# A change to a kernel

A Trainium2 kernel in raw Bass. Each change is traced through the code before it is run; then its result is given, and at the end why.

## The inputs

From the reference program:

~~~python
D_MODEL = 1024
BATCH = 1
SEQ = 256
DEPTH = 2
HGRN_HEADS = 8
HGRN_EXPAND = 128
HGRN_VDIM = 128
HGRN_KEY_WIDTH = HGRN_HEADS * HGRN_EXPAND
HGRN_VAL_WIDTH = HGRN_HEADS * HGRN_VDIM
HGRN_SCALE = HGRN_EXPAND ** -0.5
CHUNK = 64
F_MIN = 1e-6
CONV_CH = D_MODEL
CONV_K = 3
D_FF = 2816
N_EXPERTS = 8
TOP_K = 2
EPS = 1e-6
N_DENSE = (DEPTH + 1) // 2
N_MOE = DEPTH // 2
IN_SPLITS = (HGRN_KEY_WIDTH, HGRN_KEY_WIDTH, HGRN_VAL_WIDTH, HGRN_VAL_WIDTH,
             CONV_CH, CONV_CH, CONV_CH, D_MODEL, D_MODEL)
IN_WIDTH = sum(IN_SPLITS)
HEAD_DIM = 64
ROT_DIM = HEAD_DIM // 4
ROPE_THETA = 500000.0
Q_BLOCK = 128
NEG = -1e30
PLE_DIM = 256
DA_HEADS = 4
DA_QK = DA_HEADS * 2 * HEAD_DIM
DA_VDIM = 2 * HEAD_DIM
DA_WIDTH = DA_HEADS * DA_VDIM
DSA_HEADS = 8
DSA_WIDTH = DSA_HEADS * HEAD_DIM
IDX_HEADS = 8
IDX_DIM = 64
DSA_TOPK_MAX = 256
NSA_GROUPS = 2
NSA_HPG = 4
NSA_HEADS = NSA_GROUPS * NSA_HPG
NSA_WIDTH = NSA_HEADS * HEAD_DIM
KV_C = NSA_GROUPS * HEAD_DIM
CMP_LEN = 32
def setup_inputs(seed=0):
    out = dict(first_inputs(seed))
    for name, value in second_inputs(seed + 1).items():
        if name != "x":
            out[name + "_2"] = value
    return out
def setup_inputs(seed=0):
    import zlib
    import numpy as np
    out = dict(_drawn_inputs(seed))
    spreads = {}
    factors = {'lower_bounds': 4.711,
     'norm_g_2': 3.622,
     'diff_lambda_2': 3.309,
     'diff_subln_g_2': 8.0,
     'cmp_pe_k_2': 8.0,
     'cmp_pe_v_2': 4.64,
     'ple_norm_g_2': 70.36,
     'final_norm_g_2': 22.705}
    for name, (base, spread) in spreads.items():
        noise = np.random.default_rng([zlib.crc32(name.encode()), seed]).standard_normal(out[name].shape)
        drawn = base * np.exp(spread * noise) if base else spread * noise
        out[name] = __import__('jax').numpy.asarray(drawn.astype(out[name].dtype))
    for name, factor in factors.items():
        out[name] = (out[name] * factor).astype(out[name].dtype)
    return out
~~~

## The kernel

This version passes the check below. Parts that the changes do not touch are left out, as marked.

~~~python
import math
from contextlib import ExitStack
import numpy as np
import concourse.bass as bass
from concourse import mybir
F32 = mybir.dt.float32
I32 = mybir.dt.int32
ALU = mybir.AluOpType
ACT = mybir.ActivationFunctionType
AX_X = mybir.AxisListType.X
P = 128
T = 256
TH = T // P
D = 1024
KD = D // P
W = 512
# ... lines 17 to 27 left out
CH = 64
# ... lines 29 to 56 left out
Z_COLS = 5600
# ... lines 58 to 63 left out
Z_ORDER = (6, 7, 8, 9, 0, 1, 4, 5, 3, 10, 2)
# ... lines 65 to 162 left out
UP = order_of_ups()
SPLIT_UP = {key: n for n, key in enumerate(key for key in UP if key[0] not in "sq")}
# ... lines 165 to 169 left out
class Pages:
    def __init__(self):
        self.slot, self.land, self.free, self.top, self.top_free, self.part, self.split = [], [], [], [], [], [], []
        self.first = {}
# ... lines 174 to 177 left out
    def phase(self, name, count, split=True, slots=NP, tops=tuple(range(TOPS)), whole=(), turn=0):
        n0 = len(self.slot)
        self.first[name] = n0
# ... lines 181 to 213 left out
def build(nc, A, out):
    ctx = ExitStack()
    with ctx:
        def sb(name, shape, dt=F32):
            return ctx.enter_context(nc.sbuf_tensor(name, shape, dt))[:]
        def sem(name):
            return ctx.enter_context(nc.semaphore(name))
# ... lines 221 to 230 left out
        htok, hT_top = sb_parts("htok", [P, TH, D], [("hT_top", [P, TH, KD, P])])
# ... lines 232 to 274 left out
        plg = area(3072, TH, D)
        squared = area(21760, D)
# ... lines 277 to 329 left out
        frow = rt[:].rearrange("p n d -> p (n d)")
        router = sb("router", [P, KD, EXPERTS])
        st = sb("st", [P, 16])
        nst = sb("nst", [P, 24])
        eps = nst[:, 23:24]
# ... lines 335 to 352 left out
        psG = ctx.enter_context(nc.psum_tensor("psG", [P, 2, 2, 512], F32))
        psX = ctx.enter_context(nc.psum_tensor("psX", [P, 4, 512], F32))
        PG = pages_of_program()
        landed = [sem(f"landed{p}") for p in range(SLOTS)]
        S = {n: sem(n) for n in NAMES.split()}
# ... lines 358 to 405 left out
        def stat(n):
            return n - (n > 4)
        def x_count(n, k):
            return 3 * (n - 1) + k + 1
# ... lines 410 to 439 left out
        def _(sp):
            count = [0]
            def small(dst, src):
                sp.dma_start(dst, src).then_inc(params, 16)
                count[0] += 1
            def load(n, src, cols, pitch=None):
                p = PG.slot[n]
                if PG.free[n]:
                    sp.wait_ge(used, PG.free[n])
                dst = raw(p).rearrange("p (a b) -> p a b", b=pitch or cols)
                sp.dma_start(dst[:, 0:src.shape[1], 0:cols], src).then_inc(landed[p], 16)
# ... lines 451 to 483 left out
            def experts():
                sp.wait_ge(S["which_on"], 1)
                before = broad = quarter = None
                for j in range(BROAD):
                    before = broad
                    broad = weights(number(which_i[0:1, RANK[j]:RANK[j] + 1]))
                    if j == WIDE:
                        sp.wait_ge(S["which_on"], 2)
# ... lines 492 to 525 left out
            def small_loads():
# ... lines 527 to 529 left out
                sp.dma_start(vector_rows[80:128, :], A["conv_w"].rearrange("l j (k p) -> (l j k) p", p=P)).then_inc(S["vectors_in"], 16)
# ... lines 531 to 557 left out
            def second_layer(l):
                w = A["w_in_2"][l]
                n = PG.first["in2", l]
                for i, t in enumerate(Z_ORDER):
                    project(n + 2 * i, w, W * t, min(W, Z_COLS - W * t))
                    if i == 4:
                        if l:
                            sp.wait_ge(S["cmp_sb"], 5 * l)
                            sp.wait_ge(S["av_read"], N_UNITS * l)
                        else:
                            sp.wait_ge(S["x_ready"], x_count(4, 2))
                        for g in range(2):
                            sp.dma_start(w2k[:, 64 * g:64 * g + 64], A["cmp_w2_k_2"][l]).then_inc(S["cmp_in"], 16)
                        for m, name in enumerate(("cmp_pe_k_2", "cmp_pe_v_2")):
                            sp.dma_start(pcT[16 * m:16 * m + 16, 0, :],
                                         A[name][l].rearrange("(a r) d -> a (r d)", r=2)).then_inc(S["cmp_in"], 16)
                        sp.dma_start(w2v[:], A["cmp_w2_v_2"][l]).then_inc(S["cmp_in"], 16)
# ... lines 575 to 583 left out
                load(PG.first["ple", l], rows(A["w_ple_2"][l]), D)
                for t in range(2):
                    project(PG.first["pleg", l] + 2 * t, A["w_ple_gate_2"][l], W * t)
            for h, name in enumerate(("x_in", "x_in_2")):
                sp.dma_start(x[:, h, :], A["x"][0, P * h:P * h + P, :]).then_inc(S[name], 16)
            first_layer(0)
            first_layer(1)
# ... lines 591 to 597 stand in the diff
        def _(pe):
            tiles = [0]
            def page(n):
                pe.wait_ge(landed[PG.slot[n]], PG.land[n])
                return PG.slot[n]
            def at_work(count, to):
                for n in range(count):
                    pe.matmul(to, ident_r, bc(ident_r.unsqueeze(1), 4, P), start=True, stop=True)
            def norm_T(n, h):
                for g in range(2):
                    pe.wait_ge(S["h_scaled"], 4 * n + 2 * h + g + 1)
                    for k in range(4):
                        mm = pe.transpose(psX[:, 2 * h + g, P * k:P * k + P], htok[:, h, W * g + P * k:W * g + P * k + P], ident)
                    mm.then_inc(S["hT_psum"], 1)
# ... lines 612 to 614 left out
            def three(dst, left, right, start, stop):
                for n, (a, c) in enumerate(((0, 0), (0, 1), (1, 0))):
                    mm = pe.matmul(dst, left[a], right[c], start=start and n == 0, stop=stop and n == 2)
# ... lines 618 to 624 left out
            def by_passes(banks, page_n, n, norm):
                for left, right in ((0, 0), (1, 0), (0, 1)):
                    if right:
                        pe.wait_ge(S["hT_parted"], part_of_h(norm, 2 + n))
                    elif not left:
                        pe.wait_ge(S["hT_topped"], part_of_h(norm, 2 + n))
                    w = both(page_n, W)[1] if left else upper_part(page_n, W)
                    for c in range(4):
                        for kk in range(4):
                            at = 4 * n + kk
                            mm = pe.matmul(two(banks[:, c // 2, T * (c % 2):T * (c % 2) + T]), w[:, kk, P * c:P * c + P], hTp[right][:, :, at, :],
                                           start=at == 0 and c % 2 == 0 and left == right == 0, stop=at == KD - 1 and c % 2 == 1 and right == 1)
                return mm
            def product_of_parts(b, n0, feature_major, cols, mid=None, norm=None):
                for n in range(2):
                    if norm is not None:
                        mm = by_passes(psG[:, b], n0 + n, n, norm)
# ... lines 642 to 645 left out
                    w = both(n0 + n, W)
# ... lines 647 to 653 left out
                            else:
                                mm = three(psG[:, b, c, 0:cols], [v[:, c, at, :] for v in hTp],
                                           [v[:, kk, 0:cols] for v in w], at == 0, at == KD - 1)
# ... lines 657 to 663 stand in the diff
                            pe.wait_ge(S["hT_parted" if left else "hT_topped"], part_of_h(norm, 2 * h + g))
# ... lines 665 to 677 stand in the diff
                def column(c, n, w):
                    for kk in range(4):
                        at = 4 * n + kk
                        mm = three(psG[:, b, c // 2, T * (c % 2):T * (c % 2) + T], [v[:, kk, P * c:P * c + P] for v in w],
                                   [v[:, at, :] for v in right], at == 0 and (half is not None or c % 2 == 0),
                                   at == KD - 1 and (half is not None or c % 2 == 1))
                    return mm
                if half:
                    w = [both(n0 + n, W) for n in range(2)]
# ... lines 687 to 694 left out
                for n in range(2):
                    w = both(n0 + n, W)
# ... lines 697 to 701 left out
            def run_parts(n, count, feature_major, widths=None, after=None):
                for t in range(count):
                    free_banks(tiles[0] + t)
                    product_of_parts((tiles[0] + t) % 2, n + 2 * t, feature_major, widths[t] if widths else W)
                    if after:
                        after(t)
                tiles[0] += count
            def residual(l, n, left, norm, flip):
                w = [None] * 4
                for h in range(TH):
                    for t in range(2):
                        for kk in range(KD):
# ... lines 714 to 718 left out
                            mm = three(psG[:, h ^ flip, t, :], [v[:, kk, P * h:P * h + P] for v in left],
# ... lines 720 to 722 left out
                        elif t:
                            mm.then_inc(S["half_done"], 1)
                        if h and t == 0:
                            norm_T(norm, 0)
# ... lines 727 to 778 left out
            def feed_forward():
# ... lines 780 to 793 left out
                def up_first():
                    for h in range(TH):
                        for part in range(2):
                            for g in range(2):
                                for left, right in ((0, 0), (0, 1), (1, 0)):
                                    pe.wait_ge(S["hT_parted" if left else "hT_topped"], part_of_h(1, 2 * h + g))
# ... lines 800 to 837 left out
                outcome(STEPS - 1, 0, 1, w[1]).then_inc(S["half_done"], 1)
                outcome(STEPS - 2, 1, 0, w[0])
                outcome(STEPS - 1, 1, 0, w[1]).then_inc(S["half_done"], 1)
# ... lines 841 to 865 left out
            def experts():
# ... lines 867 to 1002 left out
                def up_tile(j, c):
# ... lines 1004 to 1009 left out
                    for part in range(2):
                        if wide and part:
                            bank(1, "m_hid", UP["t", WIDE, c] + 1)
                        for g in range(KD // per):
# ... lines 1014 to 1024 left out
                            if wide:
                                if g == 0:
                                    aside = bank(2, "m_part", SPLIT_UP["n", c] + 1) if part == 0 else bank(3, "m_top", UP["q", c] + 1)
# ... lines 1028 to 1190 left out
                at_work(5, psG[:, 0, 0, :])
# ... lines 1192 to 1196 left out
                for p in range(DENSE):
# ... lines 1198 to 1212 left out
                    elif p < DENSE - 1:
# ... lines 1214 to 1217 left out
            def bank_free(l, i):
# ... lines 1219 to 1221 left out
                elif j >= 18:
                    pe.wait_ge(S["proj_read"], 5 * l + j - 17)
                elif j >= 0:
# ... lines 1225 to 1234 left out
            def behind(l, i):
                if i == 15:
                    keys_by_token(l, 1)
                if i == 17:
                    outputs(l, 0)
            def first_layer(l):
# ... lines 1241 to 1246 stand in the diff
                        pe.wait_ge(S["consts"], N_CONSTS)
                        pe.wait_ge(S["first_in"], 16)
                        pe.wait_ge(S["vectors_in"], 16 * N_VECTORS)
                        pe.transpose(psX[:, 0, 0:P], vector_rows, ident).then_inc(S["vectors_T"], 1)
# ... lines 1251 to 1254 left out
                    product_of_parts(i % 2, n + 2 * i, not 4 <= t < 8, W, mid=lambda: within(l, i),
                                     norm=None if i else 0)
                    behind(l, i)
# ... lines 1258 to 1275 left out
            def first_tile_by_tokens(n0):
                passes = ((0, 0, 0, 0), (0, 0, 0, 1), (0, 0, 1, 0), (0, 1, 0, 0), (0, 1, 1, 0), (1, 0, 0, 0), (1, 0, 0, 1), (1, 0, 1, 0),
                          (0, 1, 0, 1), (1, 1, 0, 0), (1, 1, 1, 0), (1, 1, 0, 1))
                for n, (h, g, left, right) in enumerate(passes):
                    if n == 3:
                        norm_T(2, 1)
                    pe.wait_ge(S["hT_parted" if left else "hT_topped"], part_of_h(2, 2 * h + g))
                    w = both(n0 + g, W)[1] if right else upper_part(n0 + g, W)
                    for kk in range(4):
                        mm = pe.matmul(psG[:, 0, h, :], hTp[left][:, h, 4 * g + kk, :], w[:, kk, :],
                                       start=g == kk == left == right == 0, stop=g == right == 1 and kk == 3)
# ... lines 1287 to 1452 left out
            def compress_out(l):
# ... lines 1454 to 1456 left out
                for g in range(2):
                    mm = pe.matmul(cmp_v[:, g, :], hidc[:, g, :], w2v[:], start=True, stop=True)
# ... lines 1459 to 1465 stand in the diff
                tiles[0] += 1
                run_parts(PG.first["in2", l] + 2, 10, False, [min(W, Z_COLS - W * t) for t in Z_ORDER[1:]],
                          after=lambda i: groups_after(l, i + 1))
# ... lines 1469 to 1490 left out
                base = tiles[0]
                pe.wait_ge(S["gates_evac"], 12 * (l + 1))
                for b in range(3):
                    pe.wait_ge(S["bT_parted"], 3 * l + (1, 3, 3)[b])
                    for t in range(2):
                        n = 2 * b + t
                        free_banks(base + n)
# ... lines 1498 to 1508 left out
                    if b == 1:
                        pe.wait_ge(S["p_in"], 16 * (l + 1))
                        for k in range(2):
                            for h in range(TH):
                                mm = pe.transpose(psX[:, 0, T * k + P * h:T * k + P * h + P], PL[:, h, P * k:P * k + P], ident)
# ... lines 1514 to 1516 left out
                norm = 5 + 2 * l
                residual(2 + l, PG.first["out2", l], up_parts, norm, 0)
                w = both(PG.first["ple", l], D)
                for h in range(TH):
                    if h:
                        norm_T(norm, 1)
                    for t in range(2):
                        for k in range(2):
                            mm = three(psG[:, h, t, :], [v[:, k, P * h:P * h + P] for v in pT_parts],
                                       [v[:, k, W * t:W * t + W] for v in w], k == 0, k == 1)
# ... lines 1527 to 1536 stand in the diff
            second_layer(1)
        @block.scalar
        def _(act):
            tiles = [0]
            def do(dst, src, func, name, **kw):
                act.activation(dst, src, func, **kw).then_inc(S[name], 1)
            def top(n, cols=W):
# ... lines 1544 to 1546 left out
                    act.wait_ge(used, PG.top_free[n])
                do(part_of_page(top_of(PG.top[n]), cols), part_of_page(raw(p), cols), ACT.Copy, "topped")
            def prime():
# ... lines 1550 to 1556 stand in the diff
                do(htok[:, h, cols], x[:, h, cols], ACT.Square, "squares", accum_out=nst[:, k:k + 1])
# ... lines 1558 to 1564 stand in the diff
                for g in range(2):
                    act.wait_ge(S["hT_ready"], 4 * n + 2 * h + g + 1)
                    f = slice(4 * g, 4 * g + 4)
                    do((x_top if n == 3 else hT_top)[:, h, f, :], hT[:, h, f, :], ACT.Copy, "hT_topped")
            def norm(n, turned=True, between=None, behind_half=None):
                prime()
                squares(n, 0)
                deviation(n, 0)
                squares(n, 1)
# ... lines 1574 to 1577 left out
                squares(n, 2)
                deviation(n, 1)
# ... lines 1580 to 1583 left out
            def gated_norm(l):
                n = 6 + 2 * l
                prime()
                squares(n, 0)
                deviation(n, 0)
                act.activation(nst[:, 21:22], eps, ACT.Sigmoid)
                act.wait_ge(used, PG.first["pleg", l] + 4)
                do(plg[:, 1, W:D], psX[:, 3, :], ACT.Sigmoid, "ple_gate")
# ... lines 1592 to 1602 stand in the diff
                prime()
                for h in range(TH):
                    act.wait_ge(S["x_ready"], x_count(4, 2 * h))
                    do(squared, x[:, h, :], ACT.Square, "row_squares", accum_out=nst[:, 9 + h:10 + h])
                    act.wait_ge(S["row_on"], 2 * h + 1)
                    act.wait_ge(S["row_squares"], 2 * h + 1)
                    do(squared, htok[:, h, :], ACT.Square, "row_squares", accum_out=nst[:, 11 + h:12 + h])
                    act.wait_ge(S["row_squares"], 2 * h + 2)
                    act.wait_ge(S["row_on"], 2 * h + 2)
                    do(nst[:, 15 + h:16 + h], nst[:, 11 + h:12 + h], ACT.Sqrt, "row_dev", scale=1.0 / D, bias=nst[:, 13 + h:14 + h])
                    do(nst[:, 17 + h:18 + h], nst[:, 9 + h:10 + h], ACT.Sqrt, "row_dev", scale=1.0 / D, bias=eps)
# ... lines 1614 to 1617 left out
            def read_parts(n, count, dst, more, func=ACT.Copy, widths=None, after=None):
                for t in range(count):
                    for k in (2 * t + 2, 2 * t + 3):
                        if k < 2 * count or more:
                            top(n + k, cols=widths[k // 2] if widths and k < 2 * count else W)
# ... lines 1623 to 1625 left out
                    if after:
                        after(tiles[0] + t)
# ... lines 1628 to 1645 left out
            def squares_of_outputs(l, g):
                act.wait_ge(S["o_psum"], 2 * l + g + 1)
                act.wait_ge(S["sub_var"], 2 * l + g)
                do(o_sq, pair_of_banks(g), ACT.Square, "o_squares")
# ... lines 1650 to 1662 left out
            def behind(l, i):
                z_f = zF[:, 8:16, :]
                if i == 0 and l == 0:
                    lower_bounds()
                if i == l + 1:
                    act.wait_ge(S["z_act"], 15 * l + 2)
                    do(hd(bF), z_f, ACT.Sigmoid, "f_sig")
                    do(z_f, z_f, ACT.Sigmoid, "z_sig", scale=-1.0)
                if i == l + 2:
                    act.wait_ge(S["f_ready"], l + 1)
                    do(bF, bF, ACT.Ln, "log_f")
                if i == l + 3:
                    act.wait_ge(S["z_act"], 15 * l + 4)
                    do(hd(bQ), w_q, ACT.Sigmoid, "q_sig")
                if i in (5, 7, 9, 11):
                    exp_keys(l, (i - 5) // 2)
                if i == l + 8:
                    act.wait_ge(S["z_dve"], 4 * l + 2)
                    for k in range(KD):
                        do(w_y[:, k, :], w_b[:, k, :], ACT.Copy, "tap_on", scale=cw[:, l, 2, k:k + 1])
                if i == 12:
                    act.wait_ge(S["z_act"], 14 * l + 10)
                    g = zT[:, :, 1024:2048]
                    do(g, g, ACT.Silu, "silu_g")
                if i == 13:
                    act.wait_ge(S["scores_on"], NSUB * l + NSUB)
                    act.activation(bF, bC, ACT.Exp)
                    act.activation(eL, hc(bC)[:, :, CH - 1], ACT.Exp)
                    act.wait_ge(S["shifted_l"], l + 1)
                    do(bK, bK, ACT.Exp, "exp_l")
                if i == 14:
                    act.wait_ge(S["conv_ready"], l + 1)
                    do(c_top, w_y, ACT.Copy, "c_topped")
                if i == 15:
                    for g in range(TH):
                        act.wait_ge(S["klt_psum"], 2 * l + g + 1)
                        do(klt[:, g, :], pair_of_banks(1 - g), ACT.Copy, "klt_sb")
# ... lines 1700 to 1714 left out
            def experts():
                n0 = PG.first["experts"]
# ... lines 1717 to 1774 left out
                def top_outcome(j):
# ... lines 1776 to 1779 left out
                    for q in range(2):
                        do(y_parts[j % 2][0][:, W * q:W * q + W], psX[:, 2 * (j % 2) + q, :], ACT.Copy, "m_ytop",
                           scale=gslot[:, j:j + 1])
# ... lines 1783 to 1833 left out
                def wide_tile():
                    aside = psG[:, 0, 1, :]
# ... lines 1836 to 1902 left out
            def first_layer(l):
# ... lines 1904 to 1941 left out
                if l:
                    act.dma_start(grow, A["norm_ffn"][1:2, :].to_broadcast([P, D])).then_inc(S["grow_in"], 16)
# ... lines 1944 to 1970 left out
            def after_tile(l, i):
                if i == 3:
                    turn_read(l, 0, T_IQ, 4, SCALE)
                if i == 5:
                    turn_read(l, 1, T_CQ, 4, SCALE)
                    turn_read(l, 2, T_CR, 4, SCALE)
                    turn_read(l, 4, T_IK, 4)
                if i == 7:
                    turn_read(l, 5, T_AQ, 4, SCALE)
                    turn_read(l, 6, T_AK, 4)
                if i == 9:
                    turn_read(l, 7, T_BQ, 4, SCALE)
                    turn_read(l, 8, T_KW + 1, 2)
                    do(peT[:], score_bank(8, 1)[:, 0:32], ACT.Copy, "qT_evac")
                    if l:
                        act.wait_ge(S["rope_on"], 8)
                        row("final_norm_g_2")
                    act.wait_ge(S["tile_evac"], tiles[0] + 10)
                    for col in (A_G, B_G, C_G):
                        do(zt[:, :, col:col + W], zt[:, :, col:col + W], ACT.Silu, "branch_gates")
                    do(bgs[:], zt[:, :, C_BG:C_BG + 24], ACT.Sigmoid, "branch_gates")
                    index_relu(l, 0)
                    index_relu(l, 1)
                    top(PG.first["merge", l])
# ... lines 1995 to 2022 left out
            def squares_of_maps(l, n):
                _, qh, cs = UNITS[n]
                act.wait_ge(S["av_read"], N_UNITS * l + n + 1)
                for c in range(2):
                    do(o_tmp[:, P * c:P * c + P], av_ps[:, P * c:P * c + P], ACT.Square, "o_squares",
                       accum_out=lg[:, 9, 4 * qh + cs[c]:4 * qh + cs[c] + 1])
# ... lines 2029 to 2037 left out
            def second_layer(l):
# ... lines 2039 to 2041 left out
                base = tiles[0]
                widths = [min(W, Z_COLS - W * t) for t in Z_ORDER]
                read_parts(PG.first["in2", l], 11, lambda i, b: (zt[:, :, W * Z_ORDER[i]:W * Z_ORDER[i] + widths[i]], psG[:, b, :, 0:widths[i]]),
                           False, widths=widths, after=lambda i: after_tile(l, i - base))
# ... lines 2046 to 2054 left out
                for n in range(N_UNITS):
# ... lines 2056 to 2058 left out
                    if n == 0:
                        act.wait_ge(S["cmp_out"], l + 1)
                        do(kcT[:, :, 0:NCMP], cmp_k[:, :, 0:NCMP], ACT.Copy, "cmp_sb")
                        for c in range(4):
                            do(vbd[32 * c:32 * c + 32, c, :], cmp_v[32 * c:32 * c + 32, c // 2, :], ACT.Copy, "cmp_sb")
# ... lines 2064 to 2089 left out
                do(pT_top, psX[:, 0, :].rearrange("p (k t) -> p k t", k=2), ACT.Copy, "pT2_topped")
# ... lines 2091 to 2099 left out
                norm(5 + 2 * l, between=lambda: top(n + 1))
                top(n + 2), top(n + 3)
                if l == 0:
# ... lines 2103 to 2108 stand in the diff
            act.dma_start(vector_rows[0:16, :], A["norm_mix"].rearrange("l (k p) -> (l k) p", p=P)).then_inc(S["first_in"], 16)
            act.wait_ge(S["ident_on"], 1)
            first_layer(0)
# ... lines 2112 to 2115 left out
        def _(pool):
            n_of = {}
            def step(ins, name="pool_step"):
                ins.then_inc(S[name], 1)
                n_of[name] = n_of.get(name, 0) + 1
                pool.wait_ge(S[name], n_of[name])
            step(pool.memset(ident_made, 0.0))
            step(pool.affine_select(out=ident_made, in_=ident_made, compare_op=ALU.not_equal, fill=1.0, base=0,
                                    pattern=[[-1, P]], channel_multiplier=1), "consts")
            step(pool.memset(caus_made, 0.0))
            step(pool.affine_select(out=caus_made, in_=caus_made, compare_op=ALU.is_ge, fill=NEG, base=0,
# ... lines 2127 to 2130 left out
            step(pool.affine_select(out=cm01[:], in_=cm01[:], compare_op=ALU.is_ge, fill=0.0, base=-31,
                                    pattern=[[P, TH], [-16, 16]], channel_multiplier=1), "consts")
            step(pool.affine_select(out=cmask[:], in_=cmask[:], compare_op=ALU.is_ge, fill=NEG, base=-31,
                                    pattern=[[P, TH], [-16, 16]], channel_multiplier=1), "consts")
            step(pool.memset(smask[:], 1))
            for at in (0, CH):
                step(pool.affine_select(out=smask[at:at + CH], in_=smask[at:at + CH], compare_op=ALU.is_ge, fill=0.0,
                                        base=0, pattern=[[1, CH]], channel_multiplier=-1), "consts")
# ... lines 2139 to 2145 left out
        def _(dve):
            n_of = {}
            tiles = [0]
            def go(ins, name="dve_step"):
                ins.then_inc(S[name], 1)
                n_of[name] = n_of.get(name, 0) + 1
            def own(name="dve_step"):
                dve.wait_ge(S[name], n_of[name])
            def step(ins, name="dve_step"):
# ... lines 2155 to 2161 stand in the diff
                r = nst[:, 7 + h:8 + h]
                step(dve.reciprocal(r, nst[:, 5 + h:6 + h]))
                for g in range(2):
                    f = slice(W * g, W * g + W)
# ... lines 2166 to 2170 left out
            def by_feature(n, gain, h):
                for g in range(2):
                    dve.wait_ge(S["hT_psum"], 4 * n + 2 * h + g + 1)
                    f = slice(4 * g, 4 * g + 4)
                    ps = psX[:, 2 * h + g, :].rearrange("p (k t) -> p k t", t=P)
# ... lines 2176 to 2179 left out
            def parts(n, h):
                own("hT_ready")
                for g in range(2):
                    f = slice(4 * g, 4 * g + 4)
# ... lines 2184 to 2187 left out
            def half_done(c):
                dve.wait_ge(S["half_done"], c)
            def norm(n, gain, add, behind_half=None):
# ... lines 2191 to 2196 left out
                half_sum(n)
# ... lines 2198 to 2202 left out
                scaled(n, 1)
                by_feature(n, gain, 1)
                if n != 3:
# ... lines 2206 to 2216 stand in the diff
            def first_norm(n0):
                scaled(0, 0)
                dve.wait_ge(S["vectors_T"], 1)
                go(dve.tensor_copy(vectors[:, 0:16], psG[:, 0, 0, 0:16]))
                half_sum(0)
                scaled(0, 1)
                own()
                by_feature(0, 0, 0)
                by_feature(0, 0, 1)
                rest(n0)
                parts(0, 0)
                parts(0, 1)
            def two_norms(h):
                if h == 0:
                    dve.wait_ge(S["row_in"], 16)
                step(dve.tensor_tensor(htok[:, h, :], x[:, h, :], frow, ALU.mult), "row_on")
                dve.wait_ge(S["row_squares"], 2 * h + 1)
                step(dve.tensor_scalar(nst[:, 13 + h:14 + h], nst[:, 9 + h:10 + h], EPS / D, EPS * EPS, ALU.mult, ALU.add), "row_on")
            def two_norms_scaled(h):
                dve.wait_ge(S["row_dev"], 2 * h + 1)
                step(dve.reciprocal(nst[:, 19 + h:20 + h], nst[:, 15 + h:16 + h]))
                for g in range(2):
                    v = htok[:, h, W * g:W * g + W]
                    go(dve.tensor_scalar(v, v, nst[:, 19 + h:20 + h], None, ALU.mult), "h_scaled")
            def one_norm(h):
                dve.wait_ge(S["row_dev"], 2 * h + 2)
                step(dve.reciprocal(nst[:, 7 + h:8 + h], nst[:, 17 + h:18 + h]))
# ... lines 2244 to 2259 stand in the diff
                dve.tensor_tensor(part_of_page(rest_of(p), cols), part_of_page(raw(p), cols),
                                  part_of_page(top_of(PG.top[n]).bitcast(F32), cols), ALU.subtract).then_inc(S["parted"], 1)
            def rest_half(n, k):
                p, v = PG.slot[n], slice(1024 * k, 1024 * k + 1024)
# ... lines 2264 to 2266 left out
            def rests(n, pages, more, widths=None, after=None):
                for k in range(2, pages + 2 * more):
                    rest(n + k, cols=widths[k // 2] if widths and k < pages else W)
                    if after and k % 2:
                        after(k // 2 - 1)
                if after and not more:
                    after(pages // 2 - 1)
            def residual(n, half, k, flip):
                h, cols = PIECES[k]
                if h:
                    dve.wait_ge(used, n + 2 * k)
                    step(dve.tensor_tensor(x[:, h, cols], x[:, h, cols], psG[:, 1 - flip, k - 1, :], ALU.add), "x_ready")
                else:
                    half_done(half)
                    step(dve.tensor_tensor(x[:, 0, :], x[:, 0, :], psGf[:, flip], ALU.add), "x_ready")
            def lower_bounds():
                dve.wait_ge(S["consts"], N_CONSTS)
                dve.wait_ge(S["vectors_T"], 2)
                step(dve.tensor_copy(vectors[:, 16:P], psX[:, 0, 16:P]))
# ... lines 2286 to 2289 left out
                own()
                step(dve.tensor_copy(st[:, 10:11], ones[:, 0:1]), "init_dve")
                dve.wait_ge(S["init_act"], 1)
                step(dve.tensor_tensor(B(0), B(3), B(4), ALU.add))
                step(dve.reciprocal(B(5), B(0)))
                go(dve.tensor_tensor(B(1), B(3), B(5), ALU.mult))
                go(dve.tensor_tensor(B(2), B(4), B(5), ALU.mult))
                own()
# ... lines 2298 to 2300 left out
                own()
# ... lines 2302 to 2358 left out
            def behind(l, i):
# ... lines 2360 to 2480 left out
                step(dve.tensor_tensor(x[:, h, cols], y, x[:, h, cols], ALU.add), "x_ready")
# ... lines 2482 to 2507 left out
            def experts():
                n0 = PG.first["experts"]
# ... lines 2510 to 2602 left out
                def add(r, n):
                    h, q = n // 2, n % 2
                    dve.wait_ge(S["m_scat"], 4 * r + n + 1)
                    if "m_xadd" in n_of:
                        own("m_xadd")
                    to = x[:, h, W * q:W * q + W]
                    go(dve.tensor_tensor(to, aside_bank(r, n), to, ALU.add), "m_xadd")
                def add_second(k):
# ... lines 2611 to 2613 left out
                    else:
                        dve.wait_ge(used, n0 + EXPERT_PAGES)
# ... lines 2616 to 2717 left out
                ahead(n0 + EXPERT_PAGES)
# ... lines 2719 to 2727 left out
                rest_half(PG.first["in2", 0] + 1, 0)
                two_norms_scaled(1)
# ... lines 2730 to 2737 stand in the diff
                go(dve.tensor_tensor_scan(count1, ones[:, 0:P], ones[:, 0:P], 0.0, ALU.mult, ALU.add))
                for q in range(2):
# ... lines 2740 to 2743 left out
                own()
                go(dve.tensor_scalar(numbers, count1[:, 0:8], -1.0, None, ALU.add))
            def route():
                L = lambda i: lg[:, i, :]
                dve.wait_ge(S["logits"], 1)
                step(dve.tensor_copy(lg[:, 0:2, :], psX[:, 0:2, 0:EXPERTS]))
                for h in range(TH):
                    go(dve.max(out=L(7 + h), in_=L(h)))
                own()
# ... lines 2753 to 2755 left out
                own()
# ... lines 2757 to 2759 left out
                step(dve.scalar_tensor_tensor(out=load_of, in0=psX[:, 2, 0:EXPERTS], scalar=8.0, in1=numbers, op0=ALU.mult, op1=ALU.add))
# ... lines 2761 to 2764 left out
                step(dve.scalar_tensor_tensor(out=place, in0=psX[:, 3, 0:16].rearrange("p (h e) -> p h e", h=TH), scalar=1.0,
# ... lines 2766 to 2798 left out
            def gates():
# ... lines 2800 to 2804 left out
                above, left = lg[:, 5:7, :], lg[:, 2:4, :]
# ... lines 2806 to 3009 left out
            def after_tile(l, i, base):
                if i not in (1, 3, 5, 7):
                    return
                dve.wait_ge(S["tile_evac"], base + i + 1)
                if i == 1:
                    rope(by_head(zt, I_Q, 9), 9)
                    twice(0, I_K)
                    step(dve.tensor_scalar(iws[:], zt[:, :, I_W:I_W + 8], 8.0 ** -0.5, None, ALU.mult), "rope_on")
                if i == 3:
                    step(dve.tensor_copy(crt, zt[:, :, C_Q:C_Q + W]))
                    rope(by_head(crt, 0, 8), 8)
                    rope(by_head(zt, C_KS, 2), 2)
                    rope(by_head(zt, C_KW, 2), 2)
                    for w, col in enumerate((C_KS, C_KS + 64, C_KW, C_KW + 64)):
                        twice(1 + w, col)
                    for w, col in enumerate((C_KC, C_KC + 64, C_VC, C_VC + 64)):
                        twice(6 + w, col)
                    own()
                    step(dve.tensor_copy(st[:, 10:11], eps), "rope_on")
                if i == 5:
                    rope(by_head(zt, A_Q, 16), 16)
                    step(dve.tensor_copy(st[:, 10:11], eps), "rope_on")
                    dve.wait_ge(S["qT_psum"], TURNS * l + 4)
                    ps = psXc[:, 4:8, :]
                    go(dve.tensor_copy(cx[0:64, :, :], ps[0:64]), "x_evac")
                    go(dve.tensor_copy(cx[64:P, :, 0:T - 1], ps[64:P, :, 1:T]), "x_evac")
                if i == 7:
                    rope(by_head(zt, B_Q, 9), 9)
                    twice(5, B_K)
                    own()
                    step(dve.tensor_copy(st[:, 10:11], eps), "rope_on")
# ... lines 3041 to 3045 left out
            def ple_of(l):
                def add(k):
                    if k == 0:
                        dve.wait_ge(S["ple_gate"], 3 * l + 1)
# ... lines 3050 to 3063 stand in the diff
                base = tiles[0]
                n = PG.first["in2", l]
                m = PG.first["merge", l]
                if l:
                    rest(n), rest(n + 1)
                    gated_norm(ple_of(0))
# ... lines 3070 to 3076 stand in the diff
                rest(m)
                maxima(l, 0)
                rest(m + 1)
# ... lines 3080 to 3084 left out
                own()
# ... lines 3086 to 3203 left out
~~~

## The check

Each version is built for the chip and then run in the instruction-level simulator with its race detector on. The run must end, and the outputs must be finite and agree with the reference within bounds. A version can fail by a data race, a semaphore race, a deadlock, NaN or inf, wrong values, a read of memory that it has not written, or a refusal by the build. The simulator fills memory that was never written with NaN and refuses most reads of bytes that still belong to an earlier tile. The race detector takes semaphore waits and drains, with what follows from them, as order. Queue order serves between TensorE's matmuls and transposes, except in the row-tile case below; on another engine it does not order a compute instruction's write after an earlier compute instruction's read, whatever the distance. It also counts as data races, when nothing orders them, two engines on one PSUM bank and 32-partition quadrant, reads included; two matmuls from different row tiles of one tiling mode into one bank and quadrant; and two Pool instructions in which different Q7 cores both read or both write the same 16 partitions, the cores being counted from each operand's start partition. A wait on an engine's compute instruction covers its earlier compute instructions. Most reads of SBUF or PSUM bytes last written under another tensor's name are refused, padding included.

## Change 1, to the kernel above

~~~diff
--- before.py
+++ after.py
@@ -591,7 +591,7 @@
             second_layer(0)
             second_layer(1)
             for h in range(TH):
-                sp.wait_ge(S["y_on"], h + 1)
+                sp.wait_ge(S["y_on"], (1, 5)[h])
                 sp.dma_start(out[0, P * h:P * h + P, :], x[:, h, :]).then_inc(S["out_done"], 16)
             sp.wait_ge(S["out_done"], 32)
         @block.tensor
@@ -657,7 +657,7 @@
                     mm.then_inc(used, 1)
                     if mid and n == 0:
                         mid()
-            def tile_by_halves(norm, n0, to, behind=None, first=None, pages_last=False):
+            def tile_by_halves(norm, n0, to, behind=None, first=None, pages_last=False, ahead_of_last=None):
                 for h in range(TH):
                     for g in range(2):
                         for left, right in ((0, 0), (1, 0), (0, 1)) if pages_last else ((0, 0), (0, 1), (1, 0)):
@@ -665,13 +665,15 @@
                             if right and pages_last and h == 0 and g == 1:
                                 behind()
                             w = both(n0 + g, W)[1] if right else upper_part(n0 + g, W)
+                            if ahead_of_last and h == g == left == 1:
+                                ahead_of_last()
                             for kk in range(4):
                                 mm = pe.matmul(to(h), hTp[left][:, h, 4 * g + kk, :], w[:, kk, :], start=g == 0 and kk == 0 and left == right == 0,
                                                stop=g == 1 and kk == 3 and (right if pages_last else left) == 1)
+                            if h == 0 and g == 1 and left == right == 0 and behind and not pages_last:
+                                behind()
                         if h:
                             mm.then_inc(used, 1)
-                        elif g == 0 and behind and not pages_last:
-                            behind()
                         elif g == 1 and first:
                             mm.then_inc(S[first], 1)
             def mixed(b, n0, right, mid=None, half=None):
@@ -1241,6 +1243,7 @@
                 if l == 0:
                     norm_T(0, 0)
                     norm_T(0, 1)
+                    at_work(5, psG[:, 1, 1, :])
                 n = PG.first["in", l]
                 for i, t in enumerate(IN_ORDER[l]):
                     if l == 0 and i == 1:
@@ -1459,7 +1462,8 @@
                 mm.then_inc(S["cmp_out"], 1)
             def second_layer(l):
                 norm = 4 + 2 * l
-                norm_T(norm, 0)
+                if l == 0:
+                    norm_T(norm, 0)
                 free_banks(tiles[0])
                 b = tiles[0] % 2
                 tile_by_halves(norm, PG.first["in2", l], lambda h: psG[:, b, h, :], behind=lambda: norm_T(norm, 1), pages_last=l == 0)
@@ -1527,10 +1531,12 @@
                 mm.then_inc(used, 1)
                 n = PG.first["pleg", l]
                 tile_by_halves(norm, n, lambda h: psX[:, h, :])
-                tile_by_halves(norm, n + 2, lambda h: psX[:, 2 + h, :], first="half_done")
+                tile_by_halves(norm, n + 2, lambda h: psX[:, 2 + h, :], first="half_done",
+                               ahead_of_last=None if l else lambda: norm_T(6, 0))
             pe.wait_ge(S["ident_on"], 3)
             pe.wait_ge(S["first_in"], 16)
             pe.transpose(psG[:, 0, 0, 0:16], vector_rows[0:16], ident[0:16, 0:16]).then_inc(S["vectors_T"], 1)
+            at_work(8, psG[:, 1, 1, :])
             first_layer(0)
             first_layer(1)
             second_layer(0)
@@ -1550,7 +1556,9 @@
                 act.activation(nst[:, 22:23], eps, ACT.Sqrt)
             def squares(n, k):
                 h, cols = PIECES[k]
-                if n:
+                if n in (6, 8):
+                    act.wait_ge(S["x_ready"], x_count(n, (1, 0, 2)[k]))
+                elif n:
                     act.wait_ge(S["x_ready"], x_count(n, k))
                 else:
                     act.wait_ge(S["x_in_2" if h else "x_in"], 16)
@@ -1558,7 +1566,7 @@
             def deviation(n, h):
                 if h:
                     act.wait_ge(S["variance"], stat(n) + 1)
-                act.wait_ge(S["squares"], 3 * stat(n) + 1 + 2 * h)
+                act.wait_ge(S["squares"], 3 * stat(n) + (3 if h else 2 if n in (6, 8) else 1))
                 do(nst[:, 5 + h:6 + h], nst[:, 2 * h:2 * h + 1], ACT.Sqrt, "deviation", scale=1.0 / D,
                    bias=nst[:, 3:4] if h else eps)
             def top_hT(n, h):
@@ -1592,11 +1600,14 @@
                 if l == 0:
                     top_hT(n, 0)
                 prime()
-                squares(n, 1)
                 squares(n, 2)
                 deviation(n, 1)
                 if l == 0:
                     top_hT(n, 1)
+                    return
+                v = plg[:, 1, W:D]
+                act.wait_ge(S["y_on"], 3)
+                do(x[:, 1, W:D], v, ACT.Copy, "y_on", scale=nst[:, 8:9])
             def row(name):
                 act.dma_start(frow, A[name].rearrange("(o d) -> o d", o=1).to_broadcast([P, D])).then_inc(S["row_in"], 16)
             def two_norms():
@@ -2103,6 +2114,7 @@
                     top(PG.first["in2", 1]), top(PG.first["in2", 1] + 1)
                 act.wait_ge(used, n + 2)
                 do(plg[:, :, 0:W], psX[:, 0:2, :], ACT.Sigmoid, "ple_gate")
+                squares(6 + 2 * l, 1)
                 act.wait_ge(S["half_done"], (6, 8)[l])
                 do(plg[:, 0, W:D], psX[:, 2, :], ACT.Sigmoid, "ple_gate")
                 gated_norm(l)
@@ -2155,7 +2167,7 @@
                 go(ins, name)
                 own(name)
             def half_sum(n):
-                dve.wait_ge(S["squares"], 3 * stat(n) + 2)
+                dve.wait_ge(S["squares"], 3 * stat(n) + (1 if n in (6, 8) else 2))
                 go(dve.tensor_scalar(nst[:, 3:4], nst[:, 1:2], 1.0 / D, EPS, ALU.mult, ALU.add), "variance")
             def scaled(n, h):
                 dve.wait_ge(S["deviation"], 2 * stat(n) + h + 1)
@@ -2206,11 +2218,11 @@
                     parts(n, 1)
             def gated_norm(add):
                 add(0)
+                half_sum(6)
                 scaled(6, 0)
                 by_feature(6, 5, 0)
                 add(2)
                 parts(6, 0)
-                half_sum(6)
                 scaled(6, 1)
                 by_feature(6, 5, 1)
                 parts(6, 1)
@@ -2244,16 +2256,21 @@
                 go(dve.scalar_tensor_tensor(out=x[:, h, :], in0=x[:, h, :], scalar=nst[:, 7 + h:8 + h], in1=frow,
                                             op0=ALU.mult, op1=ALU.mult))
             def last_norm(add):
-                for h in range(TH):
-                    add(2 * h)
-                    if h:
-                        half_sum(8)
-                    else:
-                        dve.wait_ge(S["row_in"], 32)
-                    dve.wait_ge(S["deviation"], 2 * stat(8) + h + 1)
-                    step(dve.reciprocal(nst[:, 7 + h:8 + h], nst[:, 5 + h:6 + h]))
-                    go(dve.scalar_tensor_tensor(out=x[:, h, :], in0=x[:, h, :], scalar=nst[:, 7 + h:8 + h], in1=frow,
-                                                op0=ALU.mult, op1=ALU.mult), "y_on")
+                left, right = slice(0, W), slice(W, D)
+                gained = lambda f: go(dve.tensor_tensor(plg[:, 1, f], x[:, 1, f], frow[:, f], ALU.mult))
+                add(0)
+                half_sum(8)
+                dve.wait_ge(S["row_in"], 32)
+                gained(left)
+                dve.wait_ge(S["deviation"], 2 * stat(8) + 1)
+                step(dve.reciprocal(nst[:, 7:8], nst[:, 5:6]))
+                go(dve.scalar_tensor_tensor(out=x[:, 0, :], in0=x[:, 0, :], scalar=nst[:, 7:8], in1=frow,
+                                            op0=ALU.mult, op1=ALU.mult), "y_on")
+                add(2)
+                step(dve.tensor_tensor(plg[:, 1, right], x[:, 1, right], frow[:, right], ALU.mult), "y_on")
+                dve.wait_ge(S["deviation"], 2 * stat(8) + 2)
+                step(dve.reciprocal(nst[:, 8:9], nst[:, 6:7]), "y_on")
+                go(dve.tensor_scalar(x[:, 1, left], plg[:, 1, left], nst[:, 8:9], None, ALU.mult), "y_on")
             def rest(n, cols=W):
                 p = PG.slot[n]
                 dve.wait_ge(S["topped"], PG.part[n])
@@ -2730,8 +2747,6 @@
                 rest_half(PG.first["in2", 0] + 1, 1)
                 by_feature(4, 4, 1)
                 parts(4, 1)
-                one_norm(0)
-                one_norm(1)
             def constants_of_routing():
                 go(dve.tensor_scalar(upper_r, caus, 0.0, None, ALU.is_lt))
                 go(dve.tensor_copy(ones_r, ones[:, 0:P]))
@@ -3050,14 +3065,12 @@
                         v = plg[:, :, 0:W]
                         for h in range(TH):
                             step(dve.tensor_tensor(v[:, h, :], v[:, h, :], psG[:, h, 0, :], ALU.mult))
-                        step(dve.tensor_tensor(x[:, :, 0:W], x[:, :, 0:W], v, ALU.add))
+                        step(dve.tensor_tensor(x[:, :, 0:W], x[:, :, 0:W], v, ALU.add), "x_ready")
                     if k != 1:
                         h = k // 2
                         dve.wait_ge(S["ple_gate"], 3 * l + 2 + h)
                         v = plg[:, h, W:D]
                         step(dve.tensor_tensor(v, v, psG[:, h, 1, :], ALU.mult))
-                        if h:
-                            step(dve.tensor_copy(st[:, 10:11], eps), "x_ready")
                         step(dve.tensor_tensor(x[:, h, W:D], x[:, h, W:D], v, ALU.add), "x_ready")
                 return add
             def second_layer(l):
@@ -3070,7 +3083,12 @@
                 else:
                     dve.wait_ge(S["init_act"], 4)
                 widths = [min(W, Z_COLS - W * t) for t in Z_ORDER]
-                rests(n, 22, False, widths, after=lambda i: after_tile(l, i, base))
+                def aside(i):
+                    if l == i == 0:
+                        one_norm(0), one_norm(1)
+                        own()
+                    after_tile(l, i, base)
+                rests(n, 22, False, widths, after=aside)
                 tiles[0] += 11
                 blocks_of(l)
                 index(l, 0)
~~~

### Trace

1. Hunks in order.
- SP: the second output DMA waits `y_on` 5 instead of 2.
- `tile_by_halves`: gains `ahead_of_last`; `behind` moves from after h0/g0 to after the first pass of h0/g1.
- PE: `at_work(5, ...)` and `at_work(8, ...)` write psG[:,1,1].
- PE `second_layer`: `norm_T(norm, 0)` runs only for l=0; for l=1 `norm_T(6, 0)` runs inside the second pleg tile.
- ACT `squares`/`deviation`: new `x_ready` and `squares` numbers for n=6, 8; piece 1 comes first.
- ACT: `squares(6 + 2 * l, 1)` moves before the `half_done` wait; the last norm gets an ACT `y_on` write of x[:,1,W:D].
- DVE: `half_sum` number, `gated_norm` order, new `last_norm` using plg[:,1], `one_norm` moved to `aside(0)`, `x_ready` increments moved in `ple_of`.

2. `y_on` counts. DVE gives 1 (x[:,0]), 2 (plg right), 3 (reciprocal) and 4 (x left). ACT waits 3, then adds one, so the total is 5. The DVE's own waits are `>= 2` and `>= 3`, and ACT cannot add before 3, so no foreign increment meets them. SP's `>= 1` is met by x[:,0] alone, and 5 needs all. Closed by `act.wait_ge(S["y_on"], 3)`.

3. `last_norm` data. `gained(left)` writes plg[:,1,0:W] after `add(0)` has consumed the gates there under `step`. The reciprocal's `step` waits for it before the later `tensor_scalar`. The DVE write of x[:,1,left] follows `half_sum(8)`, which waited for ACT's read of that piece. ACT's write of x[:,1,right] follows its own `squares` wait in `deviation(8, 1)` and the DVE's read at `y_on` 2. frow is read after `row_in` 32. The scalar nst[:,8:9] is written by increment 3. ACT scales a Copy by a column elsewhere already, so the operand is legal.

4. `x_ready` for n=6: x_count(6,0..2) = 16, 17, 18. The left add gives 16, right h0 17, right h1 18. `(1, 0, 2)[k]` sends piece 0 to 17, piece 1 to 16 and piece 2 to 18. The deleted `st` copy supplied the old middle number, so the total stays three. `squares` with stat 5: piece 1 makes 16, piece 0 makes 17, piece 2 makes 18. `half_sum` waits 16, and the deviations wait 17 and 18. For n=8 stat is 7, giving 22, 23, 24 likewise. All agree.

5. Does ACT's early square deadlock? ACT waits x_ready 16, which the DVE gives after `ple_gate` 3l+1, already incremented by ACT. Only afterwards does the DVE wait for 3l+2. No cycle there.

6. PE's `norm_T(6, 0)` stands before the last pass of h1/g1 and waits for `h_scaled` 25 and 26. That chain needs `half_done` 6, incremented at h0/g1 of the same tile, so it is already issued. The DVE reaches it through `rest(n), rest(n+1)`, whose tops ACT makes before `used` n+2. Whether those slots need pleg's last `used` depends on `Pages`, which is left out. psX[:,0:2] has been read by ACT before `h_scaled` can rise, and the open group is in psX[:,3], another bank. The Trainium skill's PSUM page confines a `first_mm` clear to one bank, so the partial sum survives.

7. `behind` for l=1: before `norm_T(6, 1)` PE writes only psG[:,b,0], whose DVE readers ended before `h_scaled` 25. psG[:,b,1] follows `behind`, hence follows `add(2)`. psX[:,2:4] was read by ACT before `ple_gate` 3. Closed by those waits.

8. `at_work` writes psG[:,1,1] before any tile uses it; the later tile restarts with `start`. The `ident_on` 3 wait stands before the first one. The line that writes ident_r is left out.

9. `one_norm` now runs in `aside(0)`, before the first `rope` at i=1. frow is a view of `rt`; `own()` orders the reads before later DVE writes of it. x's next use is a later residual. No printed line overwrites x or frow between.

10. Now the moved `squares(6 + 2 * l, 1)` itself. Its output is `htok[:, h, cols]`, that is htok[:,1,0:W] with PIECES[1] being the left half of h=1. Who still uses those bytes? The allocation is `htok, hT_top = sb_parts("htok", [P, TH, D], [("hT_top", [P, TH, KD, P])])`: one name and one shape, with a second name of exactly the same size (2·1024 = 2·8·128). Does hT_top lie on htok? The helper's body is left out. The printed use fits an overlay: `top_hT` writes hT_top[:,h,4g:4g+4] only after the transposes of htok[:,h,512g:512g+512], the same byte range, and `(x_top if n == 3 else hT_top)` spares htok exactly in the norm before the experts.

11. Following that reading for n=6. Before the change, ACT issued piece 1 after `act.wait_ge(used, PG.first["pleg", l] + 4)`, so all pleg products of h=1 had ended. Piece 0 came after `half_done`, so all products of h=0 had ended. The change keeps the second order and drops the first. ACT now waits only for `used` n+2 (first pleg tile done) and x_ready 16. Meanwhile PE's second pleg tile, at h=1, g=0, reads `hTp[left][:, h, 4 * g + kk, :]` with left=0, which on shape is hT_top[:,1,0:4,:], the bytes of htok[:,1,0:512]. Nothing orders those matmuls before ACT's write: `half_done` is waited for only in the next line, and it covers h=0 alone. The DVE's left add also waits for nothing from the second tile. The same holds at n=8.

12. If the two are disjoint instead, htok[:,1] has as its last readers the transposes of norm 5 or 7, which ended before `used` n+2, and the write is safe.

13. Weighing: counters, banks and the new last norm close on printed lines. The open place is the early square over htok[:,1,0:W], with the second pleg tile's reads of hT_top[:,1] unordered. On the overlay reading this is a race on every schedule, in layer 0 first; a mid-tile read could also be refused as another tensor's bytes, or give wrong values. The forecast is a data race, held back by the hidden `sb_parts`.

Verdict before the run: it fails with a data race (chance of passing: 40 in 100).

### Result

The version read memory that it had not written, or went out of bounds.

~~~text
RuntimeError: Attempt to read data for sbuf tensor hT_top (id: 12) accessed memory that's potentially conflicting with
  - htok (line 218, 
~~~

## Trying a fix

Step 11 found it: `hT_top` (id 12) is what the second `pleg` tile reads, and `htok` names the bytes that the early `squares(6 + 2 * l, 1)` overwrote. The message is cut after line 218. The early square needs another output; `plg[:, 1, W:D]` awaits its gate.

~~~diff
--- before.py
+++ after.py
@@ -1563,5 +1563,6 @@
                 else:
                     act.wait_ge(S["x_in_2" if h else "x_in"], 16)
-                do(htok[:, h, cols], x[:, h, cols], ACT.Square, "squares", accum_out=nst[:, k:k + 1])
+                dst = plg[:, 1, W:D] if n in (6, 8) and k == 1 else htok[:, h, cols]
+                do(dst, x[:, h, cols], ACT.Square, "squares", accum_out=nst[:, k:k + 1])
             def deviation(n, h):
                 if h:
~~~

The square keeps its early place but leaves `hT_top[:, 1]` alone, for n=6 and n=8. `deviation(n, 0)` waits for `squares` 17 or 23, so the later sigmoid into `plg[:, 1, W:D]` is ordered after it. DVE rewrites all of htok[:,1] only after ACT passed `used` n+4. The left-out areas may have another user of those `plg` bytes, and page slots could still block `norm_T(6, 0)`; both look less likely than a pass. Chance of passing: 77 in 100.

The patched version passed the check.

The run confirms that the second output place lets the early square keep its position; the patched version was not run on a chip. The patch cures the fault and gives up no overlap that the printed lines show. It occupies `plg[:, 1, W:D]` from `used` n+2 instead of n+4. That no other area needs those bytes then, and that page slots do not block `norm_T(6, 0)`, were guesses at left-out lines; the pass bears both out for this check.

## Why change 1 failed

The rule that decides the case is the check's own: most reads of bytes last written under another tensor's name are refused, and this matmul's read is one of them. The body of `sb_parts` is left out, but the message names `htok` as what conflicts with `hT_top`, which bears out the overlay. What protected these lines before the change was `act.wait_ge(used, PG.first["pleg", l] + 4)` in `gated_norm`, passed only when both tiles had ended. The result on a chip could be wrong too: the Trainium skill's architecture overview calls unsynchronised access to the same memory a real hazard, and the matmul could take squares for features.

The trace in hindsight. Steps 10 and 11 reached the cause; step 13 forecast the wrong kind of failure. It ranked "a data race" first and left the refusal as "a mid-tile read could also be refused as another tensor's bytes".

The printed order leaves room for the refusal, though it gives no times. `tile_by_halves` runs `for h in range(TH)`, so 2·3·4 = 24 matmuls of h=0 come before the first h=1 read. The path to the write is one Sigmoid on ACT, the DVE's two products and left add, and one Square on ACT. A write that lands in that interval precedes the read, and the check refuses such a read under the other name. The lack of order is real as well, but the run stopped at the read.

Step 12 kept a disjoint layout open although step 10 had already quoted the equal sizes and the choice of `x_top` where `n == 3`, which pointed to the overlay. The counts in step 4 (16, 17, 18 and 22, 23, 24) recount correctly, and the patched version passed with them unchanged. No second fault showed.

To carry over. When a call with a throwaway output is moved ahead of a wait, check which later reads use that output's bytes under another name. If nothing orders the two, that is a data race; if the write lands before such a read, this check may stop by refusing the read instead of reporting the race.
